# A change to a kernel

A Trainium2 kernel in raw Bass. Each change is traced through the code before it is run; then its result is given, and at the end why.

## The inputs

From the reference program:

~~~python
D_MODEL = 1024
BATCH = 1
SEQ = 512
DEPTH = 2
N_MIXERS = 4
HEAD_DIM = 64
ROPE_THETA = 500000.0
ROT_DIM = HEAD_DIM // 4
Q_BLOCK = 128
A_HEADS = 16
A_KV_HEADS = 4
A_WINDOW = 128
B_HEADS = 16
B_Q_RANK = 384
B_KV_RANK = 256
B_NOPE = 64
B_ROPE = 32
B_V = 64
C_HEADS = 16
C_KV_HEADS = 4
C_CMP_LEN = 32
C_CMP_STRIDE = 16
C_CMP_HIDDEN = 128
C_SEL_LEN = 64
C_N_SEL = 16
C_WINDOW = 512
D_HEADS = 8
D_SUB = 64
M_GROUPS = 4
M_PER_GROUP = 8
M_EXPERTS = M_GROUPS * M_PER_GROUP
M_TOPK = 2
M_HIDDEN = 512
LN_EPS = 1e-5
RMS_EPS = 1e-6
CTX_LEN = 256
GRID_W = 64
EPS = 1e-6
NEG_INF = -1e30
GLA_HEADS = 6
GLA_DK = 32
GLA_DV = 64
GLA_LOWRANK = 16
GLA_TAU = 16.0
GLA_CHUNK = 16
ROPE_BASE = 10000.0
SC_WIDTH = 256
SC_GROUPS = 4
NA_HEADS = 6
NA_DH = 64
NA_WIN_ROWS = 8
NA_WIN_COLS = 16
FFN_DIM = 2816
GLA_QK = GLA_HEADS * GLA_DK
GLA_V = GLA_HEADS * GLA_DV
NA_W = NA_HEADS * NA_DH
MIX_WIDTH = GLA_V + SC_WIDTH + NA_W
_drawn_inputs = setup_inputs
def setup_inputs(seed=0):
    out = dict(first_inputs(seed))
    for name, value in second_inputs(seed + 1).items():
        if name != "x":
            out[name + "_2"] = value
    return out
def setup_inputs(seed=0):
    import zlib
    import numpy as np
    out = dict(_drawn_inputs(seed))
    spreads = {}
    factors = {'a_sinks': 6.532,
     'b_q_norm': 8.0,
     'b_kv_norm': 7.293,
     'gla_wg2_fw_2': 2.717,
     'gla_bg_fw_2': 8.0,
     'gla_wg2_bw_2': 2.858,
     'gla_bg_bw_2': 8.0,
     'gla_norm_g_2': 6.408,
     'sc_conv_b_2': 8.0,
     'na_rpb_2': 64.0,
     'ffn_conv_b_2': 7.059,
     'norm_ffn_g_2': 2.954}
    for name, (base, spread) in spreads.items():
        noise = np.random.default_rng([zlib.crc32(name.encode()), seed]).standard_normal(out[name].shape)
        drawn = base * np.exp(spread * noise) if base else spread * noise
        out[name] = jnp.asarray(drawn.astype(out[name].dtype))
    for name, factor in factors.items():
        out[name] = (out[name] * factor).astype(out[name].dtype)
    return out
~~~

## The kernel

This version passes the check below. Parts that the changes do not touch are left out, as marked.

~~~python
import math
from contextlib import ExitStack
import numpy as np
import concourse.bass as bass
from concourse import mybir
F32 = mybir.dt.float32
F32R = mybir.dt.float32r
I32 = mybir.dt.int32
ALU = mybir.AluOpType
ACT = mybir.ActivationFunctionType
AX_X = mybir.AxisListType.X
P = 128
DM = 1024
KD = DM // P
T = 512
NT = T // P
TC = 256
NTC = TC // P
NTT = NT + NTC
BANK = 512
NEG = -1e30
DEPTH = 2
# ... lines 23 to 25 left out
DH = 64
A_HEADS, A_KV, A_ROT = 16, 4, 8
B_HEADS, B_QR, B_KVR, B_NOPE, B_ROPE, B_V = 16, 384, 256, 64, 32, 64
B_DQ = B_NOPE + B_ROPE
B_DOWN = B_QR + B_KVR + B_ROPE
GROUPS, PER_GROUP, EXPERTS, HID = 4, 8, 32, 512
# ... lines 32 to 35 left out
GLA_H, GLA_DK, GLA_DV, GLA_LR, CHUNK, GLA_TAU = 6, 32, 64, 16, 16, 16.0
QK = GLA_H * GLA_DK
GV = GLA_H * GLA_DV
NCH = (T + TC) // CHUNK
HG = 3
NA_H = 6
GRID_W, NA_WIN = 64, 16
# ... lines 43 to 87 left out
    return at, np.concatenate([a.astype(np.float32) for a in parts.values()], 1)
class Order:
    def __init__(self, eng, sem):
        self.eng, self.sem, self.n = eng, sem, 0
    def done(self, ins):
        self.n += 1
        ins.then_inc(self.sem, 1)
        self.eng.wait_ge(self.sem, self.n)
class Program:
    def __init__(self, nc, ins, out):
        self.nc, self.ins, self.out = nc, ins, out
        self.uid = 0
    class Sems:
        def __init__(self, prog, phase):
            self.prog, self.phase, self.all = prog, phase, []
        def __call__(self, name):
            s = self.prog.nc.alloc_semaphore(f"{self.phase}_{name}_{self.prog.uid}")
            self.prog.uid += 1
            self.all.append(s)
            return s
    def end(self, sems):
        self.nc.clear_and_free_semaphores(sems.all)
        self.nc.all_engine_barrier()
    def sbuf(self, ctx, name, shape, dt=F32):
        self.uid += 1
        return ctx.enter_context(self.nc.sbuf_tensor(f"{name}_{self.uid}", shape, dt))
    def const(self, name):
        a, n = self.const_at[name]
        return self.consts[:, a:a + n]
    def load(self, name, pairs):
        nc, sem = self.nc, self.Sems(self, name)
        loaded_sp, loaded_act = sem("loaded_sp"), sem("loaded_act")
        with nc.Block() as block:
            @block.sync
            def _(sp):
                for dst, src in pairs[0::2]:
                    sp.dma_start(dst, src).then_inc(loaded_sp, 16)
                sp.wait_ge(loaded_sp, 16 * len(pairs[0::2]))
            @block.scalar
            def _(act):
                for dst, src in pairs[1::2]:
                    act.dma_start(dst, src).then_inc(loaded_act, 16)
# ... lines 130 to 136 stand in the diff
        ident = self.const("ident")
        def psum_of(g):
            srcs, dst, _, _ = groups[g]
            w = srcs[0].shape[1]
            return self.ps[0:w, g % banks, 0:sum(s.shape[0] for s in srcs)]
        with nc.Block() as block:
            @block.tensor
            def _(pe):
                for g, (srcs, dst, _, _) in enumerate(groups):
# ... lines 146 to 152 left out
                    ins.then_inc(turned, 1)
            @block.vector
            def _(dve):
                for g in range(0, len(groups), 2):
                    srcs, dst, scale, bias = groups[g]
                    dve.wait_ge(turned, g + 1)
# ... lines 159 to 162 left out
                    else:
                        dve.tensor_scalar(dst, psum_of(g), scale, bias, ALU.mult, ALU.add).then_inc(out_v, 1)
            @block.scalar
            def _(act):
                for g in range(1, len(groups), 2):
                    srcs, dst, scale, bias = groups[g]
                    act.wait_ge(turned, g + 1)
                    if scale is None:
                        act.copy(dst, psum_of(g)).then_inc(out_a, 1)
                    elif bias is None:
                        act.activation(dst, psum_of(g), ACT.Copy, scale=scale).then_inc(out_a, 1)
                    else:
                        act.activation(dst, psum_of(g), ACT.Identity, bias=bias, scale=scale).then_inc(out_a, 1)
            if beside is not None:
# ... lines 177 to 182 stand in the diff
        R = ring.shape[1]
        w_in = [sem(f"weights{r}") for r in range(R)]
        product, out_v, out_a, step = sem("product"), sem("out_v"), sem("out_a"), sem("step")
        banks = 8
        jobs, last_of_slot = [], []
        for s, (_, js) in enumerate(slots):
# ... lines 189 to 195 left out
        for n, (s, out, pairs, leave) in enumerate(jobs):
# ... lines 197 to 204 left out
        with nc.Block() as block:
            @block.sync
            def _(sp):
                for s, (src, _) in enumerate(slots):
                    if s >= R:
                        sp.wait_ge(product, last_of_slot[s - R])
                    sp.dma_start(ring[0:src.shape[0], s % R, 0:src.shape[1]], src).then_inc(w_in[s % R], 16)
# ... lines 212 to 246 left out
            def _(act):
                for n, (s, out, pairs, leave) in enumerate(jobs):
                    if not leaves[n][0]:
                        continue
                    act.wait_ge(product, n + 1)
                    if leave[1] is None:
                        act.copy(out, psum_of(n)).then_inc(out_a, 1)
                    else:
                        act.activation(out, psum_of(n), ACT.Copy, scale=leave[1]).then_inc(out_a, 1)
        tmp_ctx.close()
        self.end(sem)
    def split(self, name, parts):
        nc, sem = self.nc, self.Sems(self, name)
# ... lines 260 to 262 left out
            def _(act):
                for src, high, low in parts:
                    act.copy(high, src).then_inc(high_done, 1)
            @block.vector
            def _(dve):
                for n, (src, high, low) in enumerate(parts):
                    dve.wait_ge(high_done, n + 1)
                    dve.tensor_tensor(low, src, high.bitcast(F32), ALU.subtract)
        self.end(sem)
    def stream(self, name, X, K, blocks, convolution=None):
        nc, sem = self.nc, self.Sems(self, name)
        R, S, banks = 4, 2, 8
        ntok = X.shape[2]
        raw_in = [sem(f"raw_in{r}") for r in range(R)]
        high, low, used = sem("high"), sem("low"), sem("used")
        out_v, out_a, step, parted = sem("out_v"), sem("out_a"), sem("step"), sem("parted")
        taps_in, conv_step = sem("taps_in"), sem("conv_step")
        ctx = ExitStack()
        W = self.sbuf(ctx, "w_raw", [P, R, BANK])
        WS = [self.sbuf(ctx, n, [P, S, BANK], F32R) for n in ("w_high", "w_low")]
# ... lines 283 to 322 left out
            def _(sp):
                def tile(c, k, n, rest, turns):
                    src, w = blocks[c][0], blocks[c][1]
                    sp.wait_ge(low, n + 1)
                    sp.dma_start(W[:, rest, 0:w], src[:, bass.ds(k * w, w)]).then_inc(raw_in[rest], 16)
                def load_taps(c, k):
                    if c == 0 and k == K - 1 and convolution is not None:
                        sp.dma_start(convolution[1][:, :, :], convolution[2]).then_inc(taps_in, 16)
                tiles(sp, tile, load_taps)
# ... lines 332 to 447 left out
    def attention(self, name, units, dk, dv=DH):
        nc, sem = self.nc, self.Sems(self, name)
        scored, exps, turned, turned_out, mixed, left = (sem(n) for n in (
            "scored", "exps", "turned", "turned_out", "mixed", "left"))
        shifted, masked, act_step, dve_step = sem("shifted"), sem("masked"), sem("act_step"), sem("dve_step")
        NK = max(sum(k.shape[1] for k in u[1]) for u in units)
        ctx = ExitStack()
# ... lines 455 to 458 left out
        ident = self.const("ident")
# ... lines 460 to 462 left out
        S = [self.ps[:, 0:2, :].rearrange("p b n -> p (b n)"), self.ps[:, 2:4, :].rearrange("p b n -> p (b n)")]
        TP = self.ps[:, 4:6, :].rearrange("p b n -> p (b n)")
        O = [self.ps[:, 6, 0:dv], self.ps[:, 7, 0:dv]]
        with nc.Block() as block:
# ... lines 467 to 504 left out
            def _(dve):
                order = Order(dve, dve_step)
                def leave(u):
# ... lines 508 to 546 left out
            def _(act):
                def exp(u):
                    b, n = u % 2, nk[u]
                    act.wait_ge(shifted, u + 1)
                    if u >= 2:
                        act.wait_ge(turned, u - 1)
# ... lines 553 to 555 left out
                    if units[u][3] is not None:
                        act.activation(stat[:, c, 3:4], units[u][3], ACT.Exp, bias=stat[:, c, 1:2]).then_inc(act_step, 1)
# ... lines 558 to 563 left out
                for u in range(U):
                    act.wait_ge(turned, u + 1)
                    if u >= 2:
                        act.wait_ge(mixed, u - 1)
                    act.copy(pT[:, u % 2, 0:nk[u]], TP[:, 0:nk[u]]).then_inc(turned_out, 1)
                    if u + 2 < U:
# ... lines 570 to 576 stand in the diff
            "turned", "out_v", "out_a", "mixed", "left", "step"))
        aside = sem("aside")
        units = [(g, i, *u) for g, (us, _, _) in enumerate(groups) for i, u in enumerate(us)]
# ... lines 580 to 583 left out
        RING = LEAD + 2
        SLOTS, TURNS = (2, 1) if wide else (4, 2)
        by_dve = [u % share == share - 1 for u in range(U)]
        turn = [sum(1 for v in range(u) if by_dve[v] == by_dve[u]) for u in range(U)]
        ctx = ExitStack()
        if scores_at is None:
            s_sb = self.sbuf(ctx, "scores", [P, RING, max(nk)])
            scores_at = [s_sb[:, r, :] for r in range(RING)]
        RING = len(scores_at)
        pT = self.sbuf(ctx, "expsT", [P, 2, max(nk)])
        stat = self.sbuf(ctx, "stat", [P, 4, 6, G])
        ident, zeros = self.const("ident"), self.const("causal")
        bank = lambda b, n: self.ps[:, b:b + (2 if wide else 1), :].rearrange("p b n -> p (b n)")[:, 0:n]
        S = lambda u: bank((u % SLOTS) * (2 if wide else 1), nk[u])
# ... lines 598 to 602 left out
        with nc.Block() as block:
# ... lines 604 to 645 left out
            def _(dve):
# ... lines 647 to 675 left out
                def leave(g):
# ... lines 677 to 683 left out
                    dve.tensor_tensor(groups[g][2], O(g).rearrange("p (i d) -> p i d", i=n),
                                      row(g, RECIP).unsqueeze(2).broadcast_to([P, n, dv]), ALU.mult).then_inc(left, 1)
                def turn_out(u):
                    dve.wait_ge(turned, u + 1)
                    if u >= 2:
                        dve.wait_ge(mixed, u - 1)
# ... lines 690 to 695 stand in the diff
                    u = n - LEAD
                    if 0 <= u < U and by_dve[u]:
                        turn_out(u)
# ... lines 699 to 701 left out
            def _(act):
                def exp(u):
# ... lines 704 to 708 left out
                    act.activation(r, r, ACT.Exp, bias=of(u, SHIFT), accum_out=of(u, SUM)).then_inc(exps, 1)
                def turn_out(u):
                    act.wait_ge(turned, u + 1)
                    if u >= 2:
                        act.wait_ge(mixed, u - 1)
                    act.copy(pT[:, u % 2, 0:nk[u]], TP(u)).then_inc(out_a, 1)
# ... lines 715 to 721 left out
                def _(pool):
                    beside(pool, aside)
        ctx.close()
        self.end(sem)
    def norm(self, name, tiles, kind, eps, loads=()):
        nc, sem = self.nc, self.Sems(self, name)
        stats, roots, scales, step, loaded = (sem(n) for n in ("stats", "roots", "scales", "step", "loaded"))
        normed, gained, biased = sem("normed"), sem("gained"), sem("biased")
        ctx = ExitStack()
# ... lines 731 to 741 left out
                def _(sp):
                    for dst, src in loads:
                        sp.dma_start(dst, src).then_inc(loaded, 16)
# ... lines 745 to 792 left out
            def _(pool):
                if biases:
                    pool.wait_ge(loaded, 16 * len(loads))
                    for i, (src, dst, gain, bias) in enumerate(tiles[:-1]):
                        pool.wait_ge(gained, i + 1)
                        pool.tensor_tensor(dst, dst, bias, ALU.add).then_inc(biased, 1)
                    pool.wait_ge(biased, n - 1)
# ... lines 800 to 802 left out
        nc, sem = self.nc, self.Sems(self, name)
        step = sem("step")
# ... lines 805 to 824 left out
        groups = []
# ... lines 826 to 834 left out
        ins, H = self.ins, self.H
# ... lines 836 to 886 left out
        nc, sem = self.nc, self.Sems(self, "a_split")
# ... lines 888 to 892 left out
            def _(act):
                for t in range(NT):
                    for half in range(2):
                        act.copy(KS[:, t, 0, :, half, :], k[:, t]).then_inc(k_high, 1)
                for t in range(NT):
                    act.copy(QS[:, t, :, 0, :], q[:, t]).then_inc(q_high, 1)
            @block.vector
            def _(dve):
                for t in range(NT):
                    for half in range(2):
                        dve.wait_ge(k_high, 2 * t + half + 1)
                        dve.tensor_tensor(KS[:, t, 1, :, half, :], k[:, t], KS[:, t, 0, :, half, :].bitcast(F32),
                                          ALU.subtract)
                for t in range(NT):
                    dve.wait_ge(q_high, t + 1)
                    dve.tensor_tensor(QS[:, t, :, 1, :], q[:, t], QS[:, t, :, 0, :].bitcast(F32), ALU.subtract)
# ... lines 909 to 917 left out
        nc, ins, H = self.nc, self.ins, self.H
# ... lines 919 to 1048 left out
                def _(act):
                    act.wait_ge(grouped, 1)
                    act.activation(ge[:, :, :], gd[:, :, :], ACT.Exp).then_inc(exp_g, 1)
                    act.wait_ge(ranked, 1)
                    act.activation(e21[:, :], d21[:, :], ACT.Exp).then_inc(exp_2, 1)
# ... lines 1054 to 1064 left out
    def experts(self, layer, cm):
        nc, ins = self.nc, self.ins
# ... lines 1067 to 1069 left out
        UNIT = KD * HID // 2
        ORDER = [(m, b, half) for m, b in ((0, 0), (1, 0), (2, 1), (0, 1), (1, 1), (2, 0)) for half in range(2)]
        NU = len(ORDER)
        LATE = (4, 5)
        RAW, HIGH, LOW = 6, 6, 4
# ... lines 1075 to 1079 left out
            high, low, used = sem("high"), sem("low"), sem("used")
# ... lines 1081 to 1111 left out
                    def load(v, i):
                        m, b, half = ORDER[v]
                        e = i + (base + PAIRS * b)
                        sp.dma_start(WR[:, v % RAW, :], weights[m][bass.ds(e, 1)].rearrange(
                            "e p n -> p (e n)")[:, half * UNIT:(half + 1) * UNIT]).then_inc(raw_in[v % RAW], 16)
# ... lines 1117 to 1213 left out
                    def fold(n, b, m):
                        pe.wait_ge(rest_out, n * 4 + (2 * b + m + 1))
                        pe.matmul(GU[b][m], RAISE[:, :], REST[:, m, :], start=False, stop=True,
                                  skip_group_check=True).then_inc(folded, 1)
# ... lines 1218 to 1308 left out
                            def low_of(n, v):
                                lower(v, n * NU + (v + 1), n * NU + (v + 1 + HIGH - LOW))
# ... lines 1311 to 1411 left out
            in_sp, step = [sem(f"in{t}") for t in range(NT)], sem("step")
# ... lines 1413 to 1415 left out
                def _(sp):
                    for t in range(NT):
                        sp.dma_start(YT[:, t], Y[t * 2 * P:(t + 1) * 2 * P].rearrange("(p r) d -> p r d", r=2)).then_inc(in_sp[t], 16)
                @block.vector
                def _(dve):
                    order = Order(dve, step)
                    for t in range(NT):
                        order.done(dve.tensor_scalar(H[:, t, :], H[:, t, :], ALPHA, None, ALU.mult))
                        dve.wait_ge(in_sp[t], 16)
                        for r in range(2):
                            order.done(dve.scalar_tensor_tensor(out=H[:, t, :], in0=YT[:, t, r, :],
                                       scalar=cm["weight"][:, t, r:r + 1], in1=H[:, t, :], op0=ALU.mult, op1=ALU.add))
# ... lines 1428 to 1438 left out
    def latent_layer(self):
        ins, H, nc = self.ins, self.H, self.nc
        with ExitStack() as outer:
            O = self.sbuf(outer, "o_rows", [P, NT, DM])
            with ExitStack() as ctx:
# ... lines 1444 to 1446 left out
                with ExitStack() as c2:
                    C = self.sbuf(c2, "down", [P, NT, B_DOWN])
                    split = B_QR
# ... lines 1450 to 1461 left out
                    half = B_ROPE // 2
                    cos = self.const("rope_b_cos").rearrange("p (t d) -> p t d", t=NT)
                    sin = self.const("rope_b_sin").rearrange("p (t d) -> p t d", t=NT)
                    with ExitStack() as c3:
                        tm = self.sbuf(c3, "rope_tmp", [P, 3, NT, half])
# ... lines 1467 to 1482 left out
                    with ExitStack() as c3:
                        tm = self.sbuf(c3, "rope_tmp", [P, 3, B_HEADS, half])
# ... lines 1485 to 1494 left out
                with ExitStack() as c2:
                    K = self.sbuf(c2, "k", [P, NT, B_HEADS, B_DQ])
                    pairs = []
# ... lines 1498 to 1505 left out
                groups, per = [], 4
# ... lines 1507 to 1519 left out
    def copies(self, name, pairs):
        nc, sem = self.nc, self.Sems(self, name)
        by_v, by_p = sem("by_v"), sem("by_p")
        with nc.Block() as block:
            @block.vector
            def _(dve):
                for dst, src in pairs[0::2]:
                    dve.tensor_copy(dst, src).then_inc(by_v, 1)
                dve.wait_ge(by_v, len(pairs[0::2]))
            @block.gpsimd
            def _(pool):
                for dst, src in pairs[1::2]:
                    pool.tensor_copy(dst, src).then_inc(by_p, 1)
                if len(pairs) > 1:
                    pool.wait_ge(by_p, len(pairs[1::2]))
# ... lines 1535 to 1626 stand in the diff
            XN = self.sbuf(ctx, "xn", [P, tiles, DM])
            gain = self.sbuf(ctx, "gain", [P, KD])
            A = self.sbuf(ctx, "scale", [P, 2, KD])
            MC = self.MC[:, layer, :].rearrange("p (v j k) -> p v j k", v=2, j=6)
# ... lines 1631 to 1633 left out
            sem = self.Sems(self, name + "_scale")
            step = sem("step")
            with nc.Block() as block:
                @block.vector
                def _(dve):
                    order = Order(dve, step)
                    for v in range(2):
                        order.done(dve.scalar_tensor_tensor(out=A[:, v, :], in0=MC[:, v, 3 * which + 1, :], scalar=1.0,
                                                            in1=gain[:, :], op0=ALU.add, op1=ALU.mult))
            self.end(sem)
# ... lines 1644 to 1653 left out
    def mixer_layer(self, layer):
        nc, ins = self.nc, self.ins
        last = layer == DEPTH - 1
        upd = NT if last else NTT
        with ExitStack() as outer:
            MX = self.sbuf(outer, "mixT", [P, KD, T + TC])
            UG = self.sbuf(outer, "u_gla", [P, NTT, 2 * QK + GV + 2 * GLA_LR])
            UR = self.sbuf(outer, "u_r", [P, upd, GV])
            LR = self.sbuf(outer, "lowrankT", [GLA_LR + 1, 2, T + TC])
            with ExitStack() as ctx:
                UV = self.sbuf(ctx, "u_nav", [P, NTT, NA_H * DH])
                NQ = self.sbuf(ctx, "naqT", [P, NA_H, upd * P], F32R)
                NK = [self.sbuf(ctx, f"nakT_{w}", [P, NA_H, T + TC], F32R) for w in ("high", "low")]
                conv = ExitStack()
                SC = self.sbuf(conv, "scT", [P, 6, upd * P])
                def set_ones(pool, done):
                    pool.memset(LR[:, :, :], 1.0).then_inc(done, 1)
                    pool.wait_ge(done, 1)
                def finish_convolution(pool, done):
                    for j in range(2):
                        pool.tensor_tensor(MX[:, 3 + j, 0:upd * P], SC[:, 2 + j, :], SC[:, j, :],
# ... lines 1675 to 1680 stand in the diff
                                            lambda t: ("copy", None))
                              for w, n, out, tiles in (("w_qk", 2 * QK, UG[:, :, 0:2 * QK], NTT),
                                                       ("w_v_lr", GV + 2 * GLA_LR, UG[:, :, 2 * QK:], NTT),
# ... lines 1684 to 1690 left out
                    for c in range(3):
                        cols.append((ins["w_cols"][layer, c], BANK, True, [
                            ((j * P, (j + 1) * P), (x, y), dests[4 * c + j][0](x, y), dests[4 * c + j][2])
                            for j in range(4)
# ... lines 1695 to 1709 stand in the diff
                        sin = self.const("rope_g_sin").rearrange("p (t d) -> p t d", t=NT)
                        t1, t2, t3 = tm[:, 0], tm[:, 1], tm[:, 2]
                        for t in range(NT):
# ... lines 1713 to 1715 left out
                            order.done(pool.tensor_tensor(t1, x2, s, ALU.mult))
                            order.done(pool.tensor_tensor(t2, x1, s, ALU.mult))
                            order.done(pool.tensor_tensor(t3, x1, c, ALU.mult))
# ... lines 1719 to 1725 stand in the diff
                            b = min(a + 4, upd)
# ... lines 1727 to 1732 stand in the diff
                self.stream(f"wout{layer}", MX[:, :, 0:upd * P], KD, [
                    self.rows_block(ins["w_out"][layer, c], BANK, upd,
# ... lines 1735 to 1763 stand in the diff
                    units = []
                    for h in range(g * per, (g + 1) * per):
                        keys = [(0, T), (T, T + TC)] if t < NT else [(T, T + TC)]
                        units.append(([(NQ[:, h, t * P:(t + 1) * P], [NK[w][:, h, x:y] for x, y in keys])
                                       for w in range(2)],
                                      [RB[:, h, 6 - 2 * t:14 - 2 * t, ::-1], TC] if t < NT else [TC],
                                      [UV[:, c, h * DH:(h + 1) * DH] for c in range(0 if t < NT else NT, NTT)]))
# ... lines 1771 to 1777 stand in the diff
        SL = NCH + 1
        NL = T // CHUNK
        def slot(d, c):
# ... lines 1781 to 1784 left out
        with ExitStack() as outer:
# ... lines 1786 to 1803 left out
            groups = []
# ... lines 1805 to 2053 left out
                def _(sp):
                    sp.dma_start(gain[:, :], self.ins["gla_norm_g"][layer:layer + 1, :].broadcast_to(
                        [P, GLA_DV])).then_inc(gain_in, 16)
# ... lines 2057 to 2072 left out
                def _(act):
                    act.activation(UR[:, 0:upd, :], UR[:, 0:upd, :], ACT.Silu).then_inc(gated, 1)
                    act.wait_ge(squared, 1)
                    act.wait_ge(step, 1)
                    act.activation(ms[:, 1, :], ms[:, 0, :], ACT.Sqrt, scale=1.0 / GLA_DV,
                                   bias=eps_t[:, :]).then_inc(rooted, 1)
            self.end(sem)
    def ffn_layer(self, layer):
        nc, ins = self.nc, self.ins
        last = layer == DEPTH - 1
# ... lines 2083 to 2102 left out
    def ffn_up(self, layer, XS, AT, ntok, segs):
        nc, ins = self.nc, self.ins
        UNIT = KD * 2 * P
        with ExitStack() as ctx:
            sem = self.Sems(self, f"up{layer}")
            raw_in, taps_in = sem("raw_in"), sem("taps_in")
            high, low, multiplied = sem("high"), sem("low"), sem("multiplied")
# ... lines 2110 to 2123 left out
            with nc.Block() as block:
                @block.sync
                def _(sp):
                    sp.dma_start(CV[:, :, :, :], ins["ffn_conv"][layer]).then_inc(taps_in, 16)
                    def tile(f, b):
                        sp.wait_ge(low, f + 1)
                        sp.dma_start(W[:, :], ins["ffn_w_up"][bass.ds(f + layer * NF, 1)].rearrange(
                            "e p n -> p (e n)")).then_inc(raw_in, 16)
                    tiles(sp, tile)
# ... lines 2133 to 2150 left out
                def _(act):
# ... lines 2152 to 2158 left out
                    def tile(f, b):
# ... lines 2160 to 2163 left out
                        for ab in range(2):
                            act.activation(Z[:, ab, :], U(b, ab)[:, 0:ntok], ACT.Identity,
                                           bias=cv[:, bass.ds(f * 8 + (4 * ab + 3), 1)],
# ... lines 2167 to 2171 left out
                def _(dve):
# ... lines 2173 to 2180 left out
                    def tile(f, b):
                        if not (isinstance(f, int) and f == NF - 1):
                            lower(f + 1, 1 - b)
                        for ab in range(2):
# ... lines 2185 to 2191 left out
                            dve.wait_ge(step, (f * 2 + (ab + 1)) * len(segs))
# ... lines 2193 to 2202 left out
            self.end(sem)
    def finish(self):
        with ExitStack() as ctx:
            g = self.sbuf(ctx, "gain", [P, DM])
            self.norm("final", [(self.H[:, t, :], self.H[:, t, :], g[:, :], None) for t in range(NT)], "rms", RMS_EPS,
                      [(g[:, :], self.ins["final_norm_g"].broadcast_to([P, DM]))])
            self.load("store", [(self.out[t * P:(t + 1) * P, :], self.H[:, t, :]) for t in range(NT)])
    def build(self):
        nc = self.nc
        with ExitStack() as ctx:
            self.ps = ctx.enter_context(nc.psum_tensor("banks", [P, 8, BANK], F32))
# ... lines 2214 to 2218 left out
            self.load("start", [(self.consts[:, :], self.ins["consts"]),
                                (self.H[:, :, :], self.ins["x"].rearrange("(t p) d -> p t d", p=P)),
                                (C[:, :, :], self.ins["ctx"].rearrange("(t p) d -> p t d", p=P)),
                                (self.sinks[:, :], self.ins["a_sinks"].broadcast_to([P, A_HEADS]))])
            self.rows = nc.dram_tensor("token_rows", (T, DM), F32).ap()
# ... lines 2224 to 2229 stand in the diff
            self.latent_layer()
            self.moe_layer(1)
            self.second_block()
# ... lines 2233 to 2235 left out
        for layer in range(DEPTH):
# ... lines 2237 to 2241 left out
def lay_out(inputs):
# ... lines 2243 to 2251 left out
    a["b_w_ukv"] = split_columns(inputs["b_w_ukv"][0], BANK)
    a["b_w_o"] = split_columns(inputs["b_w_o"][0], BANK)
    a["b_q_norm"], a["b_kv_norm"] = inputs["b_q_norm"], inputs["b_kv_norm"]
# ... lines 2255 to 2261 stand in the diff
    c = np.cumsum([0, QK, QK, GV, GLA_LR, GLA_LR, GV, 256, 256, 256, NA_H * DH, NA_H * DH, NA_H * DH])
    whole = lambda x: np.stack([split_columns(y, y.shape[1])[0] for y in x])
    a["w_qk"], a["w_v_lr"], a["w_r"] = (whole(w[:, :, c[i]:c[j]]) for i, j in ((0, 2), (2, 5), (5, 6)))
# ... lines 2265 to 2268 left out
    a["gla_norm_g"] = inputs["gla_norm_g_2"]
    taps = lambda w, b: np.concatenate([w, b[:, None, :]], 1)
    a["sc_conv"] = taps(inputs["sc_conv_w_2"], inputs["sc_conv_b_2"]).reshape(DEPTH, 4, 2, P).transpose(0, 3, 2, 1)
# ... lines 2272 to 2278 stand in the diff
    a["ffn_w_down"] = np.stack([split_columns(w, BANK) for w in inputs["ffn_w_down_2"]])
    a["final_norm_g"] = inputs["final_norm_g_2"][None, :]
    router = np.concatenate([inputs["moe_w_group"], inputs["moe_w_expert"]], -1)
# ... lines 2282 to 2293 left out
    arrays, ins = {}, {}
    for name, a in lay_out({k: _np.asarray(v) for k, v in inputs.items()}).items():
        arrays[f"in_{name}_dram"] = a
        ins[name] = nc.dram_tensor(f"in_{name}_dram", a.shape, mybir.dt.from_np(a.dtype), kind="ExternalInput").ap()
# ... lines 2298 to 2301 left out
~~~

## The check

Each version is built for the chip and then run in the instruction-level simulator with its race detector on. The run must end, and the outputs must be finite and agree with the reference within bounds. A version can fail by a data race, a semaphore race, a deadlock, NaN or inf, wrong values, a read of memory that it has not written, or a refusal by the build. The simulator fills memory that was never written with NaN and refuses most reads of bytes that still belong to an earlier tile.

## Change 1, to the kernel above

~~~diff
--- before.py
+++ after.py
@@ -130,7 +130,7 @@
                 if len(pairs) > 1:
                     act.wait_ge(loaded_act, 16 * len(pairs[1::2]))
         self.end(sem)
-    def transpose(self, name, groups, beside=None):
+    def transpose(self, name, groups, beside=None, loads=None):
         nc, sem = self.nc, self.Sems(self, name)
         turned, out_v, out_a, aside = sem("turned"), sem("out_v"), sem("out_a"), sem("aside")
         banks = 8
@@ -177,6 +177,10 @@
                 @block.gpsimd
                 def _(pool):
                     beside(pool, aside)
+            if loads is not None:
+                @block.sync
+                def _(sp):
+                    loads(sp)
         self.end(sem)
     def project(self, name, ring, slots):
         nc, sem = self.nc, self.Sems(self, name)
@@ -570,7 +574,7 @@
                         exp(u + 2)
         ctx.close()
         self.end(sem)
-    def grouped_attention(self, name, groups, dv, wide, share, scores_at=None, beside=None):
+    def grouped_attention(self, name, groups, dv, wide, share, scores_at=None, beside=None, before_mask=None):
         nc, sem = self.nc, self.Sems(self, name)
         scored, masked, shifted, exps, sunk = (sem(n) for n in ("scored", "masked", "shifted", "exps", "sunk"))
         turned, out_v, out_a, mixed, left, step = (sem(n) for n in (
@@ -690,6 +694,8 @@
                     dve.tensor_copy(pT[:, u % 2, 0:nk[u]], TP(u)).then_inc(out_v, 1)
                 for n in range(U + LEAD + 2):
                     if n < U:
+                        if before_mask is not None:
+                            before_mask(dve, order, n)
                         mask(n)
                         if n in last_of:
                             shift(units[n][0])
@@ -1535,92 +1541,133 @@
         self.end(sem)
     def modulation(self):
         nc, ins = self.nc, self.ins
-        NM = 6 * DM
+        NM, JK, LOW_AT = 6 * DM, 6 * KD, 32
+        BLOCKS, UNIT, R, S = DEPTH * NM // BANK, KD * BANK // 2, 6, 4
+        PER = BLOCKS // DEPTH
         with ExitStack() as ctx:
-            CR = self.sbuf(ctx, "c_columns", [P, KD, 2])
-            CP = self.sbuf(ctx, "c_padded", [P, KD, P])
-            CS = [self.sbuf(ctx, n, [P, KD, P], F32R) for n in ("c_high", "c_low")]
-            rows = self.sbuf(ctx, "mod_rows", [2, DEPTH, NM])
-            back = self.sbuf(ctx, "mod_tiles", [2 * 6 * KD, DEPTH, P])
-            self.load("mod_c", [(CR[:, :, :], ins["c_columns"])] +
-                      [(rows[:, layer, :], ins["b_ada"][layer:layer + 1, :].broadcast_to([2, NM]))
-                       for layer in range(DEPTH)])
-            sem = self.Sems(self, "mod_silu")
-            cleared = sem("cleared")
-            with nc.Block() as block:
-                @block.vector
-                def _(dve):
-                    dve.memset(CP[:, :, :], 0.0).then_inc(cleared, 1)
-                @block.scalar
-                def _(act):
-                    act.wait_ge(cleared, 1)
-                    act.activation(CP[:, :, 0:2], CR[:, :, :], ACT.Silu)
-            self.end(sem)
-            self.split("mod_split", [(CP[:, :, :], CS[0][:, :, :], CS[1][:, :, :])])
-            BLOCKS, UNIT, R, S = DEPTH * NM // BANK, KD * BANK // 2, 4, 4
             sem = self.Sems(self, "mod")
             raw_in = [sem(f"raw_in{u}") for u in range(R)]
-            high, low, used, added = sem("high"), sem("low"), sem("used"), sem("added")
+            c_in, bias_in, cleared, silu, c_high, c_low = (sem(n) for n in (
+                "c_in", "bias_in", "cleared", "silu", "c_high", "c_low"))
+            high, low, used, rows_out = (sem(n) for n in ("high", "low", "used", "rows_out"))
+            folded, added, turned, out = (sem(n) for n in ("folded", "added", "turned", "out"))
+            parted = [sem(f"parted{layer}") for layer in range(DEPTH)]
+            back_in = [sem(f"back_in{layer}") for layer in range(DEPTH)]
+            stored = sem("stored")
+            CR = self.sbuf(ctx, "c_columns", [P, KD, 2])
+            CP = self.sbuf(ctx, "c_silu", [P, KD, 2])
+            CS = self.sbuf(ctx, "c_split", [P, KD, P], F32R)
+            BT = self.sbuf(ctx, "b_adaT", [P, DEPTH, JK])
             WR = self.sbuf(ctx, "w_raw", [P, R, UNIT])
             WS = [self.sbuf(ctx, n, [P, S, UNIT], F32R) for n in ("w_high", "w_low")]
-            rows_flat = rows[:, :, :].rearrange("v l n -> v (l n)")
+            rows = self.sbuf(ctx, "mod_rows", [LOW_AT + 2, 2, NM // 2])
+            back = self.sbuf(ctx, "mod_tiles", [2 * JK, DEPTH, 2, P])
+            final = self.sbuf(ctx, "mod_final", [2 * JK, DEPTH, P])
+            ident = self.const("ident")
+            sums = lambda layer: self.ps[:, 4 + layer, 0:2 * JK]
+            at_row = lambda c: rows[:, c // (PER // 2) % 2, c % (PER // 2) * BANK:(c % (PER // 2) + 1) * BANK]
             with nc.Block() as block:
                 @block.sync
                 def _(sp):
-                    with sp.Fori(0, BLOCKS // 2) as i:
-                        for u in range(R):
-                            sp.wait_ge(low, i * R + u + 1)
-                            sp.dma_start(WR[:, u, :], ins["w_ada"][bass.ds(i * 2 + u // 2, 1)].rearrange(
-                                "e p n -> p (e n)")[:, u % 2 * UNIT:(u % 2 + 1) * UNIT]).then_inc(raw_in[u], 16)
+                    def part(q):
+                        layer, piece = q // 2, q % 2
+                        sp.wait_ge(rows_out, (q + 1) * (PER // 2))
+                        for w, first in enumerate((0, LOW_AT)):
+                            sp.dma_start(self.mod_parts[layer, w][:, piece * (NM // 2):(piece + 1) * (NM // 2)],
+                                         rows[first:first + 2, q % 2, :]).then_inc(parted[layer], 16)
+                        if piece == 1:
+                            sp.wait_ge(parted[layer], 64)
+                            for w in range(2):
+                                sp.dma_start(back[:, layer, w, :], self.mod_parts[layer, w].rearrange(
+                                    "v (j p) -> (v j) p", p=P)).then_inc(back_in[layer], 16)
+                    for n in range(2 * BLOCKS):
+                        if n >= R:
+                            sp.wait_ge(low, n - R + 1)
+                        sp.dma_start(WR[:, n % R, :], ins["w_ada"][n // 2][:, n % 2 * UNIT:(n % 2 + 1) * UNIT]).then_inc(
+                            raw_in[n % R], 16)
+                        if n > PER and n % PER == PER // 2:
+                            part(n // PER - 1)
+                    part(2 * DEPTH - 1)
+                    for layer in range(DEPTH):
+                        sp.wait_ge(out, layer + 1)
+                        sp.dma_start(self.mod[layer].rearrange("v (j p) -> (v j) p", p=P), final[:, layer, :]).then_inc(
+                            stored, 16)
+                    sp.wait_ge(stored, 16 * DEPTH)
                 @block.scalar
                 def _(act):
-                    act.sem_inc(used, S)
-                    with act.Fori(0, BLOCKS // 2) as i:
-                        for u in range(R):
-                            act.wait_ge(raw_in[u], i * 16 + 16)
-                            act.wait_ge(used, i * R + u + 1)
-                            act.copy(WS[0][:, u % S, :], WR[:, u, :]).then_inc(high, 1)
+                    act.dma_start(CR[:, :, :], ins["c_columns"]).then_inc(c_in, 16)
+                    act.dma_start(BT[:, :, :], ins["b_adaT"]).then_inc(bias_in, 16)
+                    def leave(c):
+                        act.wait_ge(used, 2 * c + 2)
+                        if c >= PER and c % (PER // 2) == 0:
+                            layer, piece = divmod(c // (PER // 2) - 2, 2)
+                            act.wait_ge(parted[layer], 32 * (piece + 1))
+                        act.copy(at_row(c)[0:LOW_AT + 2], self.ps[0:LOW_AT + 2, c % 4, :]).then_inc(rows_out, 1)
+                    act.wait_ge(c_in, 16)
+                    act.activation(CP[:, :, :], CR[:, :, :], ACT.Silu).then_inc(silu, 1)
+                    act.wait_ge(silu, 1)
+                    act.wait_ge(cleared, 1)
+                    act.copy(CS[:, :, 0:2], CP[:, :, :]).then_inc(c_high, 1)
+                    for n in range(2 * BLOCKS):
+                        act.wait_ge(raw_in[n % R], 16 * (n // R + 1))
+                        if n >= S:
+                            act.wait_ge(used, n - S + 1)
+                        act.copy(WS[0][:, n % S, :], WR[:, n % R, :]).then_inc(high, 1)
+                        if n >= 4 and n % 2 == 0:
+                            leave(n // 2 - 2)
+                    leave(BLOCKS - 2)
+                    leave(BLOCKS - 1)
                 @block.vector
                 def _(dve):
-                    dve.sem_inc(low, R)
-                    dve.sem_inc(added, 2)
-                    def add(i, b):
-                        dve.wait_ge(used, i * R + (2 * b + 2 + S))
-                        out = rows_flat[:, bass.ds(i * (2 * BANK) + b * BANK, BANK)]
-                        dve.tensor_tensor(out, self.ps[0:2, b, :], out, ALU.add).then_inc(added, 1)
-                    def body(i, first=False):
-                        for u in range(R):
-                            dve.wait_ge(high, i * R + u + 1)
-                            dve.tensor_tensor(WS[1][:, u % S, :], WR[:, u, :], WS[0][:, u % S, :].bitcast(F32),
-                                              ALU.subtract).then_inc(low, 1)
-                            if u == 0 and not first:
-                                add(i - 1, 1)
-                            if u == 2:
-                                add(i, 0)
-                    body(0, first=True)
-                    with dve.Fori(0, BLOCKS // 2 - 1) as i:
-                        body(i + 1)
-                    add(BLOCKS // 2 - 1, 1)
+                    def low_of(n):
+                        dve.wait_ge(high, n + 1)
+                        if n >= S:
+                            dve.wait_ge(used, n - S + 1)
+                        dve.tensor_tensor(WS[1][:, n % S, :], WR[:, n % R, :], WS[0][:, n % S, :].bitcast(F32),
+                                          ALU.subtract).then_inc(low, 1)
+                    def finish(layer):
+                        dve.wait_ge(folded, layer + 1)
+                        for v in range(2):
+                            dve.tensor_tensor(self.MC[:, layer, v * JK:(v + 1) * JK], sums(layer)[:, v * JK:(v + 1) * JK],
+                                              BT[:, layer, :], ALU.add).then_inc(added, 1)
+                        dve.wait_ge(turned, layer + 1)
+                        dve.tensor_copy(final[:, layer, :], self.ps[0:2 * JK, 6 + layer, 0:P]).then_inc(out, 1)
+                    dve.memset(CS[:, :, :].bitcast(F32), 0.0).then_inc(cleared, 1)
+                    dve.wait_ge(c_high, 1)
+                    dve.tensor_tensor(CS[:, :, LOW_AT:LOW_AT + 2], CP[:, :, :], CS[:, :, 0:2].bitcast(F32),
+                                      ALU.subtract).then_inc(c_low, 1)
+                    dve.wait_ge(bias_in, 16)
+                    for n in range(2 * BLOCKS):
+                        low_of(n)
+                        if n == 2 * PER + PER - 1:
+                            finish(0)
+                    finish(1)
                 @block.tensor
                 def _(pe):
-                    with pe.Fori(0, BLOCKS // 2) as i:
-                        for u in range(R):
-                            pe.wait_ge(low, i * R + (u + 1 + R))
-                            if u % 2 == 0:
-                                pe.wait_ge(added, i * 2 + (u // 2 + 1))
-                            for k in range(KD // 2):
-                                kk = u % 2 * (KD // 2) + k
-                                for c, w in ((0, 0), (0, 1), (1, 0)):
-                                    ins_ = pe.matmul(self.ps[:, u // 2, :], CS[c][:, kk, :],
-                                                     WS[w][:, u % S, k * BANK:(k + 1) * BANK],
-                                                     start=(kk == 0 and c + w == 0), stop=(kk == KD - 1 and c == 1))
-                            ins_.then_inc(used, 1)
+                    def fold(layer):
+                        pe.wait_ge(back_in[layer], 32)
+                        for w in range(2):
+                            ins_ = pe.matmul(sums(layer), back[:, layer, w, :], ident[0:2 * JK, 0:2 * JK],
+                                             start=(w == 0), stop=(w == 1))
+                        ins_.then_inc(folded, 1)
+                        pe.wait_ge(added, 2 * (layer + 1))
+                        pe.transpose(self.ps[0:2 * JK, 6 + layer, 0:P], self.MC[:, layer, :], ident).then_inc(turned, 1)
+                    pe.wait_ge(c_low, 1)
+                    for n in range(2 * BLOCKS):
+                        c = n // 2
+                        pe.wait_ge(low, n + 1)
+                        if n % 2 == 0 and c >= 4:
+                            pe.wait_ge(rows_out, c - 3)
+                        for k in range(KD // 2):
+                            for w in range(2):
+                                ins_ = pe.matmul(self.ps[:, c % 4, :], CS[:, n % 2 * (KD // 2) + k, :],
+                                                 WS[w][:, n % S, k * BANK:(k + 1) * BANK],
+                                                 start=(n % 2 + k + w == 0), stop=(n % 2 == 1 and k == KD // 2 - 1 and w == 1))
+                        ins_.then_inc(used, 1)
+                        if n == 2 * PER + PER - 2:
+                            fold(0)
+                    fold(1)
             self.end(sem)
-            self.load("mod_out", [(self.mod[layer], rows[:, layer, :]) for layer in range(DEPTH)])
-            self.load("mod_in", [(back[:, layer, :], self.mod[layer].rearrange("v (j p) -> (v j) p", p=P))
-                                 for layer in range(DEPTH)])
-            self.transpose("mod_T", [([back[:, layer, :]], self.MC[:, layer, :], None, None)
-                                     for layer in range(DEPTH)])
     def modulated(self, name, layer, which, XT, tiles, beside=None):
         nc, ins = self.nc, self.ins
         with ExitStack() as ctx:
@@ -1675,6 +1722,9 @@
                                            ALU.mult).then_inc(done, 1)
                     pool.wait_ge(done, 2)
                 self.modulated(f"x{layer}", layer, 0, MX, NTT, set_ones)
+                bias = ExitStack()
+                bias_sems = self.Sems(self, f"rb{layer}")
+                bias_in = [bias_sems(f"bias_in{h}") for h in range(NA_H)]
                 with ExitStack() as c2:
                     taps = self.sbuf(c2, "sc_w", [P, 2, 4])
                     rows = [self.rows_block(ins[w][layer], n, tiles, lambda t, o=out: o[:, t, :],
@@ -1695,15 +1745,18 @@
                             for x, y in ((0, T), (T, T + TC))[:2 if dests[4 * c + j][1] else 1]]))
                     self.stream(f"u{layer}", MX[:, :, :], KD, cols[0:2] + rows[0:1] + cols[2:] + rows[1:],
                                 (SC, taps, ins["sc_conv"][layer], [(0, T), (T, upd * P)][:1 if last else 2]))
-                    self.transpose(f"lrT{layer}", [
-                        ([UG[:, t, 2 * QK + GV + d * GLA_LR:2 * QK + GV + (d + 1) * GLA_LR] for t in range(a, b)],
-                         LR[0:GLA_LR, d, a * P:b * P], None, None)
-                        for d in range(2) for a, b in ((0, NT), (NT, NTT))], finish_convolution)
-                conv.close()
+                RB = self.sbuf(bias, "rel_bias", [P, NA_H, 14, GRID_W])
+                def load_bias(sp):
+                    for h in range(NA_H):
+                        sp.dma_start(RB[:, h], ins["rpb_wide"][layer, h]).then_inc(bias_in[h], 16)
+                self.transpose(f"lrT{layer}", [
+                    ([UG[:, t, 2 * QK + GV + d * GLA_LR:2 * QK + GV + (d + 1) * GLA_LR] for t in range(a, b)],
+                     LR[0:GLA_LR, d, a * P:b * P], None, None)
+                    for d in range(2) for a, b in ((0, NT), (NT, NTT))], finish_convolution, load_bias)
                 with ExitStack() as c2:
-                    NO = self.sbuf(c2, "na_rows", [P, upd, NA_H * DH])
+                    NO = SC[:, 0:3, :].rearrange("p j n -> p (j n)").rearrange("p (t c) -> p t c", t=upd)
                     nh, half = 2 * GLA_H, GLA_DK // 2
-                    tm = self.sbuf(c2, "rope_tmp", [P, 3, nh, half])
+                    tm = SC[:, 3:5, :].rearrange("p j n -> p (j n)")[:, 0:3 * nh * half].rearrange("p (a h d) -> p a h d", a=3, h=nh)
                     def turn_gla(pool, done):
                         order = Order(pool, done)
                         cos = self.const("rope_g_cos").rearrange("p (t d) -> p t d", t=NT)
@@ -1719,7 +1772,8 @@
                             order.done(pool.tensor_tensor(x1, t3, t1, ALU.subtract))
                             order.done(pool.tensor_tensor(t3, x2, c, ALU.mult))
                             order.done(pool.tensor_tensor(x2, t3, t2, ALU.add))
-                    self.neighbourhood(layer, NQ, NK, UV, NO, MX, last, turn_gla)
+                    self.neighbourhood(layer, NQ, NK, UV, NO, MX, last, turn_gla, RB, bias_in)
+                    self.end(bias_sems)
                     groups = []
                     for k in range(3):
                         for a in range(0, upd, 4):
@@ -1727,6 +1781,8 @@
                             groups.append(([NO[:, t, k * P:(k + 1) * P] for t in range(a, b)],
                                            MX[:, 5 + k, a * P:b * P], None, None))
                     self.transpose(f"naT{layer}", groups)
+                bias.close()
+                conv.close()
             self.gated_linear(layer, UG, UR, LR, MX, upd)
             with ExitStack() as ctx:
                 G = self.gates(ctx, f"g1_{layer}", layer, 2, 1 if last else 2)
@@ -1735,29 +1791,13 @@
                                     lambda t, c=c: self.token_rows_of(t)[:, c * BANK:(c + 1) * BANK],
                                     lambda t, c=c: ("gated", G[:, t // NT, c * BANK:(c + 1) * BANK]))
                     for c in range(2)])
-    def neighbourhood(self, layer, NQ, NK, UV, NO, MX, last, beside):
-        nc, ins = self.nc, self.ins
-        ROWS, COLS, NJ = 2 * 8 - 1, 2 * GRID_W - 1, 14
+    def neighbourhood(self, layer, NQ, NK, UV, NO, MX, last, beside, RB, bias_in):
+        columns = self.const("columns")[:, ::-1].unsqueeze(1).broadcast_to([P, 14, GRID_W])
+        def mask_head(dve, order, n):
+            if n < NA_H:
+                dve.wait_ge(bias_in[n], 16)
+                order.done(dve.tensor_tensor(RB[:, n], RB[:, n], columns, ALU.add))
         with ExitStack() as ctx:
-            RB = self.sbuf(ctx, "rel_bias", [P, NA_H, NJ, GRID_W])
-            src = ins["rpb_padded"]
-            pairs = []
-            for r in range(2):
-                for h in range(NA_H):
-                    off = src[layer, h].offset + (1 - r) * COLS
-                    pairs.append((RB[r * GRID_W:(r + 1) * GRID_W, h],
-                                  bass.AP(src.tensor, off, [[1, GRID_W], [COLS, NJ], [1, GRID_W]])))
-            self.load(f"rb{layer}", pairs)
-            sem = self.Sems(self, f"rbm{layer}")
-            step = sem("step")
-            with nc.Block() as block:
-                @block.vector
-                def _(dve):
-                    order = Order(dve, step)
-                    v = RB[:, :, :, :].rearrange("p h j c -> p (h j) c")
-                    order.done(dve.tensor_tensor(v, v, self.const("columns")[:, ::-1].unsqueeze(1).broadcast_to(
-                        [P, NA_H * NJ, GRID_W]), ALU.add))
-            self.end(sem)
             groups, per = [], NA_H // 2
             for t in range(NT if last else NTT):
                 for g in range(2):
@@ -1771,7 +1811,7 @@
                     groups.append((units, None, NO[:, t, g * per * DH:(g + 1) * per * DH].rearrange(
                         "p (i d) -> p i d", i=per)))
             spare = [MX[:, k, :] for k in (0, 1, 2, 5, 6, 7)]
-            self.grouped_attention(f"na{layer}", groups, DH, True, 3, spare, beside)
+            self.grouped_attention(f"na{layer}", groups, DH, True, 3, spare, beside, mask_head)
     def gated_linear(self, layer, UG, UR, LR, MX, upd):
         nc, ins = self.nc, self.ins
         NC8 = P // CHUNK
@@ -2224,6 +2264,7 @@
             self.table = [nc.dram_tensor(f"slot_table{i}", (EXPERTS * T, 1), I32).ap() for i in range(DEPTH)]
             self.Y = [nc.dram_tensor(f"expert_rows{i}", (2 * T, DM), F32).ap() for i in range(DEPTH)]
             self.mod = [nc.dram_tensor(f"mod_rows{i}", (2, 6 * DM), F32).ap() for i in range(DEPTH)]
+            self.mod_parts = nc.dram_tensor("mod_parts", (DEPTH, 2, 2, 6 * DM), F32).ap()
             self.MC = ctx.enter_context(nc.sbuf_tensor("MC", [P, DEPTH, 2 * 6 * KD], F32))
             self.window_layer()
             self.moe_layer(0)
@@ -2255,7 +2296,7 @@
     a["ctx"] = inputs["ctx_2"][0]
     a["c_columns"] = np.stack([inputs["c_2"][0], inputs["c_ctx_2"]]).reshape(2, KD, P).transpose(2, 1, 0)
     a["w_ada"] = np.concatenate([split_columns(w, BANK) for w in inputs["w_ada_2"]])
-    a["b_ada"] = inputs["b_ada_2"]
+    a["b_adaT"] = inputs["b_ada_2"].reshape(DEPTH, 6 * KD, P).transpose(2, 0, 1)
     for n in ("norm_mix_g", "norm_ffn_g"):
         a[n] = inputs[n + "_2"].reshape(DEPTH, KD, P).transpose(0, 2, 1)
     w = inputs["w_in_2"]
@@ -2272,7 +2313,10 @@
     a["ffn_conv"] = taps(inputs["ffn_conv_w_2"], inputs["ffn_conv_b_2"]).reshape(
         DEPTH, 4, 2, NF, P).transpose(0, 4, 3, 2, 1)
     edge = GRID_W - NA_WIN
-    a["rpb_padded"] = np.pad(inputs["na_rpb_2"], ((0, 0), (0, 0), (0, 0), (edge, edge)))[..., ::-1]
+    padded = np.pad(inputs["na_rpb_2"], ((0, 0), (0, 0), (0, 0), (edge, edge)))[..., ::-1]
+    p = np.arange(P)[:, None, None]
+    j, c = np.arange(14)[None, :, None], np.arange(GRID_W)[None, None, :]
+    a["rpb_wide"] = padded[:, :, j + 1 - p // GRID_W, p % GRID_W + c]
     a["w_out"] = np.stack([split_columns(x, BANK) for x in inputs["w_out_2"]])
     a["ffn_w_up"] = inputs["ffn_w_up_2"].reshape(DEPTH, KD, P, 2, NF, P).transpose(0, 4, 2, 1, 3, 5).reshape(
         DEPTH * NF, P, KD * 2 * P)
~~~

### Trace

1. Hunks.
- `transpose` gains `loads`, run on SP.
- `grouped_attention` gains `before_mask`, called on DVE before `mask(n)`.
- `modulation` is rewritten as one unrolled block. It has WR (6 slots), WS (4 slots), rows [34, 2, 3072], back, final, banks 0-3 for products, 4-5 for sums and 6-7 for the turn, with semaphores including `parted{layer}` and `back_in{layer}`.
- `mixer_layer` adds RB, `bias_in[h]`, and NO and `tm` as views of SC. `neighbourhood` masks per head.
- `mod_parts` in DRAM is new; `b_adaT` and `rpb_wide` replace two inputs.

2. Constants. NM = 6144, BLOCKS = 24, PER = 12, UNIT = 2048, JK = 48. There are 48 half blocks n, and c = n // 2. `at_row(c)` gives half c//6 % 2 and column c%6*512. For c = 0, 6, 12, 23 that is half 0, 1, 0, 1, and the last column range ends at 3072. Shapes close.

3. Weight rings. At n = 6 SP waits `low` ≥ 1, so DVE has finished with slot 0; DVE itself waited `high`, so ACT has too. At n = 4 ACT and DVE wait `used` ≥ 1, so PE has left WS slot 0. DVE's read of WS[0] precedes `low`, on which PE waits, so ACT's overwrite is ordered after it. At n = 47 the slots are 5 and 3. `raw_in[n % R]` has one transfer outstanding each, so its count is exact.

4. Product banks. PE at c = 4 waits `rows_out` ≥ 1, which is `leave(0)`. ACT runs `leave(c)` at n = 2c+4 after `used` ≥ 2c+2. PE writes all 128 columns, CS being zeroed, so reading partitions 0:34 meets written data. Rows 0:2 carry the high part and 32:34 the low part. Their sum by `fold` is high plus low, times both weight parts: the right value, with one added small term.

5. Deadlock question. SP runs `part` at n = 18, 30, 42 with q = 0, 1, 2, then q = 3 at the end. Part 0 needs `rows_out` ≥ 6, from `leave(5)` at ACT n = 14. Part 1 needs 12, from `leave(11)` at n = 26. Part 2 needs 18, from `leave(17)` at n = 38. All use weights SP issued earlier. `leave(12)` at ACT n = 28 needs part 0, and `leave(18)` at n = 40 needs part 1. `fold(0)` at PE n = 34 needs `back_in[0]`, issued by SP at n = 30. Its wait on `added` is met by DVE's `finish(0)` after n = 35, where `used` ≥ 32 and `high` ≥ 36 are reachable. No cycle.

6. The reuse of rows. `leave(12)` overwrites half 0, which part 0's two transfers read. Its guard is `act.wait_ge(parted[layer], 32 * (piece + 1))`. For c = 12, `divmod(0, 2)` is (0, 0), so `parted[0]` ≥ 32. For c = 18 it is (0, 1), so ≥ 64. What may raise `parted[0]`? Part 0 raises it by 2×16 and part 1 by another 2×16.

7. Can part 1 be in flight while `leave(12)` still waits for 32? SP issues part 1 after weight 30, needing `low` ≥ 25 and `rows_out` ≥ 12. The latter comes from `leave(11)` at ACT n = 26, before `leave(12)`. Neither wait is on part 0's semaphore; SP first waits on `parted[0]` after issuing part 1, for 64. So on a legal schedule ACT stands at `leave(12)` while part 1's transfers are in flight. Two from part 1, or a mixture of engine increments, can meet the 32.

8. Does the common SP queue order them? The Trainium skill's DMA page says completion is not FIFO per issuing engine, and that two in-flight DMAs sharing one semaphore let a wait pass before the earlier has landed. So the suspicion stands: different increments can meet that wait. Behind it is the overwrite of rows[:, 0], which part 0 reads. Normal timing makes part 0 finish far earlier, about ten weight loads before, so values would probably survive, but no wait on `parted[0]` stands between the two parts.

9. The other shared counts. `parted[1]` is waited on only at 64, its total. `back_in[layer]` is waited on at 32, its total. `stored` is waited on at 32, its total. `c_in` and `bias_in` carry one transfer each. Only the partial 32 is ambiguous.

10. Fold operands. back is [96, ..., 128] with ident [96, 96], giving [128, 96]; the DVE add has one PSUM input. The transpose of MC [128, 96] gives [96, 128] into bank 6 + layer, after `added` reaches 2 or 4. Banks differ from those in use by ACT. The `memset` into `CS[:, :, :].bitcast(F32)` writes an F32R operand through an F32 view; the Trainium skill does not say whether a builder check objects, so it stays a smaller risk.

11. Mixer. RB is allocated after c2 closed and after the stream's barrier, and `bias.close()` comes before `conv.close()`, in stack order. NO is 3·upd·128 = upd·384 elements, and `tm` needs 576 of at least 1024, in disjoint parts of SC. `finish_convolution` has read SC before that phase's barrier. The growth of a few KiB at this peak cannot be totalled, since sizes are left out.

12. Per-head masking. Units run t, then g, then h, so n = 0..5 are heads 0..5. Each waits its own `bias_in[n]` at 16, and `order.done` orders the add before `mask(n)`. The definition of `order` in that DVE block is left out. Index check: j+1−p//64 spans 0..14 of 15 rows, and p%64+c reaches 126 of 127, equal to the old access pattern's offsets. SP's loads may outlive the transpose block; the transpose's end clears only its own semaphores.

13. Weighing. The one fault the printed lines show is `leave(12)`'s wait for 32 on a semaphore that part 1 also raises without its increments being ordered after part 0's. A detector that follows orderings should report it as a semaphore race. The F32R memset is a possible build refusal, less supported. The forecast is a semaphore race in the modulation phase.

Verdict before the run: it fails with a semaphore race (chance of passing: 30 in 100).

### Result

The version failed with a semaphore race.

~~~text
SemaphoreRace: Activation (I-10708) waits for semaphore $120 mod_parted0_525 >= 32, which can be met by SP (I-10510) (incremented it to 16), SP (I-10511) (incremented it to 32) and also by SP (I-10537) (incremented it to 48), SP (I-10538) (incremented it to 64): on hardware the wait may pass after either.
~~~

## Trying a fix

Steps 6 and 7 found this. I-10708 is `leave(12)` on `mod_parted0_525` >= 32; I-10510 and I-10511 are part 0's transfers, I-10537 and I-10538 part 1's. A repair can give each part its own count; one semaphore per `q` also covers `parted[1]`.

~~~diff
--- before.py
+++ after.py
@@ -1552,5 +1552,5 @@
             high, low, used, rows_out = (sem(n) for n in ("high", "low", "used", "rows_out"))
             folded, added, turned, out = (sem(n) for n in ("folded", "added", "turned", "out"))
-            parted = [sem(f"parted{layer}") for layer in range(DEPTH)]
+            parted = [sem(f"parted{q}") for q in range(2 * DEPTH)]
             back_in = [sem(f"back_in{layer}") for layer in range(DEPTH)]
             stored = sem("stored")
@@ -1575,7 +1575,8 @@
                         for w, first in enumerate((0, LOW_AT)):
                             sp.dma_start(self.mod_parts[layer, w][:, piece * (NM // 2):(piece + 1) * (NM // 2)],
-                                         rows[first:first + 2, q % 2, :]).then_inc(parted[layer], 16)
+                                         rows[first:first + 2, q % 2, :]).then_inc(parted[q], 16)
                         if piece == 1:
-                            sp.wait_ge(parted[layer], 64)
+                            sp.wait_ge(parted[q - 1], 32)
+                            sp.wait_ge(parted[q], 32)
                             for w in range(2):
                                 sp.dma_start(back[:, layer, w, :], self.mod_parts[layer, w].rearrange(
@@ -1601,6 +1602,5 @@
                         act.wait_ge(used, 2 * c + 2)
                         if c >= PER and c % (PER // 2) == 0:
-                            layer, piece = divmod(c // (PER // 2) - 2, 2)
-                            act.wait_ge(parted[layer], 32 * (piece + 1))
+                            act.wait_ge(parted[c // (PER // 2) - 2], 32)
                         act.copy(at_row(c)[0:LOW_AT + 2], self.ps[0:LOW_AT + 2, c % 4, :]).then_inc(rows_out, 1)
                     act.wait_ge(c_in, 16)
~~~

Each `parted[q]` receives exactly two transfers of 16, so 32 is its total and no later increment can meet a wait. `leave(12)` waits on q = 0 and `leave(18)` on q = 1; SP waits on both parts of a layer before reading `mod_parts`. No wait is added that the old order did not imply, so no deadlock is expected. Two more semaphores are allocated. The larger risk is a hidden fault in the mixer's bias loads or the views of `SC`. Chance of passing: 83 in 100.

The patched version passed the check.

The patched version passed, which confirms the cause; it was not run on a chip. The patch cures the fault and gives up no part of the change. The forecast's "No wait is added that the old order did not imply" is false of `leave(12)`: the old 32 did not imply that part 0 had landed, and the new one does. The feared mixer fault did not show. `back_in` and `stored` are already waited on at their totals. `raw_in` in `modulation` is waited on at partial counts, but `sp.wait_ge(low, n - R + 1)` orders each reload of a slot after ACT's wait for the load before it, so it needs no mending.

## Why change 1 failed

An increment that a wait for at least a count does not count, but that could meet it in place of a counted one, is safe only if it is ordered after the wait or after the increments that the wait counted. Part 1's are ordered after neither. The Trainium skill's DMA page gives the reason: transfers in flight together on one semaphore can fill each other's count.

Before the change `rows` was not reused, and `load` waited for its semaphores' totals, with a barrier in `end`.

Twelve weight loads are issued between the two parts; on a chip it was not run.

The trace in hindsight. Steps 6 to 8 decided it, and they hold: they name the partial count, the later part that can fill it, and the missing wait between the two. Step 9 rightly clears the rest, since 64 is the full total wherever it is waited on, in `leave(18)` too.

The failing version reached the simulator, which settles step 10's doubt about `memset` through `bitcast(F32)` and step 11's doubt about space, as far as the build goes. The patched version keeps that memset and the mixer's hunks and passes. Step 12's `order` and step 11's sizes rested on left-out lines and did not bear on the outcome.

To carry over. When a change lets successive DMAs raise one semaphore and waits for a partial count, check that the later DMA's increments are ordered after that wait, or after the increments that the wait counts. If neither holds, add such an order, or use a semaphore for each piece and wait for its full total.
